# A change to a kernel

A Trainium2 kernel in raw Bass. Each change is traced through the code before it is run; then its result is given, and at the end why.

## The inputs

From the reference program:

~~~python
D_MODEL = 1024
BATCH = 1
SEQ = 256
DEPTH = 1
N_META = 16
D_MIX = D_MODEL
D_HYENA = D_MIX // 2
D_HGRN = D_MIX - D_HYENA
HYENA_ORDER = 2
SHORT_CONV = 3
FILTER_EMB = 33
FILTER_BANDS = (FILTER_EMB - 1) // 2
FILTER_HIDDEN = 64
DECAY_TARGET = 1e-2
FAST_DECAY_PCT = 0.3
SLOW_DECAY_PCT = 1.5
HGRN_HEAD_DIM = 128
HGRN_HEADS = D_HGRN // HGRN_HEAD_DIM
CHUNK = 64
N_GROUPS = 8
EXPERTS_PER_GROUP = 8
N_EXPERTS = N_GROUPS * EXPERTS_PER_GROUP
TOP_K = 2
D_EXPERT = D_MODEL // 2
MOE_BLOCK = 128
D_HYENA_PROJ = (HYENA_ORDER + 1) * D_HYENA
D_HGRN_PROJ = 5 * D_HGRN
D_IN_PROJ = D_HYENA_PROJ + D_HGRN_PROJ
EPS = 1e-6
DEPTH_2 = 2
N_MEM = 256
N_BRANCH = 5
BRANCH_WIDTH = D_MODEL // 2
N_HEADS = 4
HEAD_DIM = BRANCH_WIDTH // N_HEADS
SB_BLOCK = 128
GMLP_BLOCK = 128
GM_GROUPS = 4
CONV_WIDTH = 4
ROPE_BASE = 10000.0
_first_inputs = second_inputs
_narrow_inputs = second_inputs
_drawn_inputs = setup_inputs
def setup_inputs(seed=0):
    out = dict(first_inputs(seed))
    for name, value in second_inputs(seed + 1).items():
        if name != "x":
            out[name + "_2"] = value
    return out
def setup_inputs(seed=0):
    import zlib
    import numpy as np
    out = dict(_drawn_inputs(seed))
    spreads = {}
    factors = {'lb_bwd': 4.615,
     'b_fgate_2': 26.088,
     'hgrn_norm': 3.975,
     'filt_freq': 3.375,
     'hyena_norm': 2.772,
     'norm_ffn': 3.011}
    for name, (base, spread) in spreads.items():
        noise = np.random.default_rng([zlib.crc32(name.encode()), seed]).standard_normal(out[name].shape)
        drawn = base * np.exp(spread * noise) if base else spread * noise
        out[name] = jnp.asarray(drawn.astype(out[name].dtype))
    for name, factor in factors.items():
        out[name] = (out[name] * factor).astype(out[name].dtype)
    return out
~~~

## The kernel

This version passes the check below. Parts that the changes do not touch are left out, as marked.

~~~python
import math
from contextlib import ExitStack
import numpy as np
import concourse.bass as bass
from concourse import mybir
F32 = mybir.dt.float32
I32 = mybir.dt.int32
ALU = mybir.AluOpType
ACT = mybir.ActivationFunctionType
AX = mybir.AxisListType.X
P = 128
D = 1024
KD = D // P
# ... lines 14 to 27 left out
NE, NG, EPG = 64, 8, 8
# ... lines 29 to 163 left out
def layer_params(a, l):
# ... lines 165 to 167 left out
    c.add("mem_norm", cols(a["mem_norm_2"][l]))
# ... lines 169 to 175 left out
        self.eng, self.sem, self.base, self.n = eng, sem, 0, 0
# ... lines 177 to 179 left out
    def link(self, ins):
        self.tick(ins)
        self.eng.wait_ge(self.sem, self.base + self.n)
# ... lines 183 to 187 left out
    def __init__(self, arena, at=0):
        self.arena, self.at = arena, at
# ... lines 190 to 204 left out
def norm_rstd(act, chain, out, total, width, eps, done):
    chain.link(act.activation(out, total, ACT.Ln, bias=eps, scale=1.0 / width))
    act.activation(out, out, ACT.Exp, scale=-0.5).then_inc(done, 1)
def build_program(nc, d, spot):
    with ExitStack() as ctx:
        named = {}
        def sem(name):
            if name not in named:
                named[name] = nc.alloc_semaphore(name)
            return named[name]
        ring = ctx.enter_context(nc.sbuf_tensor("ring", [P, RING, WSLOT], F32))
        arena = ctx.enter_context(nc.sbuf_tensor("arena", [P, SHARED_W], F32))
# ... lines 217 to 367 left out
        def P2(l, name, i=0, rows=P, row=0):
            at, w = spot["layer"][name]
            return param2[row:row + rows, l * w_param2 + at + i:l * w_param2 + at + i + 1]
# ... lines 371 to 400 left out
        def layers_pe(pe):
            for plan in plans:
# ... lines 403 to 407 left out
                def strip(name, s, lhs=an):
# ... lines 409 to 419 left out
                def on_tokens(name, m, lhs=an):
# ... lines 421 to 430 left out
                def project(name, lhs=an):
# ... lines 432 to 442 left out
                last = pe.matmul(ps[:, 3, 0:SEQ], ones, an[:, 0, :], start=True, stop=True)
# ... lines 444 to 521 left out
                for k in range(KD // 2):
                    for half in range(2):
                        for gate in range(2):
                            at = FG * (2 * half + gate)
                            last = pe.matmul(ps[at:at + FG, 2, 0:SEQ], w_if[:, 2 * k + half, FG * gate:FG * (gate + 1)], an[:, 2 * k + half, :],
# ... lines 527 to 586 left out
                for p in range(PAIRS):
# ... lines 588 to 594 left out
                    for k in range(KD):
                        last = pe.matmul(ps[:, j % 2, 0:SEQ], t[:, k, :], an[:, k, :], start=(k == 0), stop=(k == KD - 1))
# ... lines 597 to 620 left out
        def layers_act(act):
# ... lines 622 to 624 left out
            for plan in plans:
# ... lines 626 to 628 left out
                def take(name, i, dst, scale=None):
# ... lines 630 to 632 left out
                    if name == "sb_v":
                        scale = pre_col[:, i:i + 1]
                    ins = act.copy(dst, src) if scale is None else act.mul(dst, src, scale)
                    ins.then_inc(sem(f"job_out{j % 2}"), 1)
                def exp_neg(name, i):
                    j = job(name, i)
                    job_done(act, j)
                    act.activation(esig[:, j % 2, :], ps[:, j % 2, 0:SEQ], ACT.Exp, scale=-1.0).then_inc(sem("jexp"), 1)
                if l == 0:
                    for k in range(KD):
                        act.activation(an[:, k, :], x_tok[:, k, :], ACT.Square, scale=P1("norm_final", k)).then_inc(sem("sq_pre"), 1)
                        act.activation(post_sq[:, k, :], x_tok[:, k, :], ACT.Square).then_inc(sem("sq_last"), 1)
                else:
                    for k in range(KD):
                        act.wait_ge(sem("x_out"), (l - 1) * KD + k + 1)
                        act.mul(x_gain[:, k, :], x_tok[:, k, :], P2(l, "norm_pre", k)).then_inc(sem("x_gain"), 1)
                        act.activation(an[:, k, :], x_tok[:, k, :], ACT.Square).then_inc(sem("sq_pre"), 1)
# ... lines 650 to 661 left out
                for m in range(2):
                    j = job("gm_v", m)
                    job_done(act, j)
                    ins = act.activation(gm_v[:, m, :], ps[:, bank_of("gm_v", j), :], ACT.Gelu_apprx_tanh, scale=pre_col[:, m:m + 1])
# ... lines 666 to 673 left out
                act.activation(gm_mv[:, :, 1], gm_mv[:, :, 1], ACT.Exp, scale=-0.5).then_inc(sem("gm_r"), 1)
                for i in range(4):
                    take("sb_k", i, sb_k[:, i, :])
                def sb_softplus(hd):
# ... lines 678 to 683 left out
                    link(act.activation(sb_sp, sb_sp, ACT.Exp, scale=-1.0))
# ... lines 685 to 695 left out
                def xa_exp(hd):
                    w("xa_max", NH, hd + 1)
                    for st in range(2):
                        act.activation(xa_l[:, hd % 2, st, :], ps[:, 2 + hd % 2, st * SEQ:(st + 1) * SEQ], ACT.Exp, scale=SCALE,
# ... lines 700 to 712 left out
                act.activation(wide_flat, ml_qk, ACT.Exp, scale=-1.0).then_inc(sem("ml_qke"), 1)
# ... lines 714 to 716 left out
                act.activation(wide_flat, wide_flat, ACT.Exp, scale=-1.0).then_inc(sem("ml_qks"), 1)
                w("mg_x", 1, 1)
                link(act.activation(ml_g[0:4, 2, :], ml_g[0:4, 1, :], ACT.Abs))
                link(act.activation(ml_g[0:4, 2, :], ml_g[0:4, 2, :], ACT.Exp, scale=-1.0))
                act.activation(ml_g[0:4, 2, :], ml_g[0:4, 2, :], ACT.Ln, bias=ones[0:4, 0:1]).then_inc(sem("mg_l"), 1)
                take("ml_v", 1, ml_v[:, 1, :])
                for i in range(4):
                    j = job("ml_o", i)
                    job_done(act, j)
                    act.activation(ml_o[:, i, :], ps[:, j % 2, 0:SEQ], ACT.Exp, scale=-1.0).then_inc(sem(f"job_out{j % 2}"), 1)
# ... lines 727 to 751 left out
                def head_rstd(tag, at):
                    w(f"{tag}_var", 1, 1)
                    link(act.activation(xr(hn_r), ps[:, at:at + 2, :].rearrange("p a b -> p (a b)"), ACT.Ln, bias=eps))
                    act.activation(xr(hn_r), xr(hn_r), ACT.Exp, scale=-0.5).then_inc(sem(f"{tag}_r"), 1)
# ... lines 756 to 772 left out
                for p in range(PAIRS):
# ... lines 774 to 780 left out
                    act.activation(esig[:, p % 2, :], ps[:, j % 2, 0:SEQ], ACT.Exp, scale=-1.0).then_inc(sem(f"job_out{j % 2}"), 1)
# ... lines 782 to 790 left out
        def layers_dve(dve):
# ... lines 792 to 794 left out
            for plan in plans:
# ... lines 796 to 798 left out
                def gate(name, i, dst):
# ... lines 800 to 806 left out
                    link(dve.reciprocal(e, e))
# ... lines 808 to 810 left out
                if l == 0:
                    for k in range(KD):
                        dve.tensor_scalar(x_gain[:, k, :], x_tok[:, k, :], P1("norm_final", k), P2(l, "norm_pre", k), ALU.mult, ALU.mult).then_inc(sem("x_gain"), 1)
# ... lines 814 to 818 left out
                for k in range(1, KD):
                    w("sq_pre", KD, k + 1)
                    ins = dve.tensor_tensor(an[:, 0, :], an[:, 0, :], an[:, k, :], ALU.add)
# ... lines 822 to 825 left out
                if l == 0:
                    dve.scalar_tensor_tensor(an[:, 0, :], post_sq[:, 0, :], EPS, an[:, 0, :], ALU.mult, ALU.add).then_inc(sem("pre_sum"), 1)
                w("pre_r", 1, 1)
                for k in range(KD):
                    dve.tensor_tensor(an[:, k, :], x_gain[:, k, :], rstd[:, 0:SEQ], ALU.mult).then_inc(sem("pre_n"), 1)
# ... lines 831 to 874 left out
                def xa_max(hd):
                    w("xl_ps", NH, hd + 1)
                    mx = xa_s[:, 2 * hd, 0:2]
                    link(dve.tensor_reduce(mx, ps[:, 2 + hd % 2, :].rearrange("p (s m) -> p s m", s=2), AX, ALU.max))
                    dve.tensor_scalar(mx, mx, -SCALE, None, ALU.mult).then_inc(sem("xa_max"), 1)
                def xa_share(hd):
                    w("xa_e", 2 * NH, 2 * hd + 2)
                    sm = xa_s[:, 2 * hd + 1, 0:2]
                    link(dve.reciprocal(sm, sm))
                    p_ = xa_l[:, hd % 2]
                    dve.tensor_tensor(p_, p_, sm.unsqueeze(2).to_broadcast([P, 2, SEQ]), ALU.mult).then_inc(sem("xa_p"), 1)
                def convolve(name, hd):
# ... lines 887 to 889 left out
                    link(dve.tensor_scalar(dst, wide[:, i, 0:SEQ], P2(l, tap, hd), None, ALU.mult))
                    for t in range(1, 4):
                        ins = dve.scalar_tensor_tensor(dst, wide[:, i, t:t + SEQ], P2(l, tap, 4 * t + hd), dst, ALU.mult, ALU.add)
# ... lines 893 to 917 left out
                dve.nop().then_inc(sem("ml_qk"), 1)
                def centre_values(name, v, sums, done):
                    for m in range(2):
                        evacuated(dve, job(name, m))
                        heads = v[:, m, :].rearrange("p (h n) -> p h n", h=NH)
                        link(dve.tensor_reduce(sums[:, m, :], heads, AX, ALU.add))
# ... lines 924 to 927 left out
                tick(dve.tensor_scalar(g0, ps[0:4, 2, 0:SEQ], P2(l, "b_i", rows=4), None, ALU.add))
                link(dve.tensor_scalar(g1, ps[FG:FG + 4, 2, 0:SEQ], P2(l, "b_f", rows=4, row=FG), None, ALU.add))
# ... lines 930 to 957 left out
                for hd in range(NH):
# ... lines 959 to 964 left out
                    link(dve.reciprocal(r, r))
# ... lines 966 to 996 left out
                for p in range(PAIRS):
# ... lines 998 to 1002 left out
                    link(dve.reciprocal(e, e))
# ... lines 1004 to 1009 left out
                    else:
                        dve.nop().then_inc(sem("merged"), 1)
# ... lines 1012 to 1026 left out
                for k in range(0, KD, 2):
                    tick(dve.scalar_tensor_tensor(post[:, k, :], post[:, k, :], P2(l, "norm_post", k), rstd[:, 0:SEQ], ALU.mult, ALU.mult))
                    link(dve.scalar_tensor_tensor(post[:, k + 1, :], post[:, k + 1, :], P2(l, "norm_post", k + 1), rstd[:, 0:SEQ], ALU.mult, ALU.mult))
# ... lines 1030 to 1054 left out
        xn = e1.take(2, D)
        e1.take(2, NG + NE)
        pick = e1.take(2, NE)
# ... lines 1058 to 1060 left out
        onehot = e1.take(2, P)
# ... lines 1062 to 1075 left out
        mem_first = spectra[:, 2, :, :].rearrange("p a b -> p (a b)").rearrange("p (a b) -> p a b", b=SEQ)
# ... lines 1077 to 1079 left out
        an = a[:, :, 0:SEQ]
# ... lines 1081 to 1092 left out
        def _(sp):
# ... lines 1094 to 1125 left out
            sp.wait_ge(sem("mem_t1"), KD)
# ... lines 1127 to 1149 left out
        def _(pe):
# ... lines 1151 to 1319 left out
                if hd >= 1 and not bwd:
                    pe.wait_ge(sem("head"), hd)
                for c in range(NCH):
                    last = pe.matmul(ps[:, out, c * CHH:(c + 1) * CHH], vt[c][0:CHH, hd * P:(hd + 1) * P],
                                     sc_m[0:CHH, b, c * CHH:(c + 1) * CHH], start=(c == 0 and not bwd), stop=False, skip_group_check=True)
                    if c != (NCH - 1 if bwd else 0):
                        i = c if bwd else c - 1
                        last = pe.matmul(ps[:, out, c * CHH:(c + 1) * CHH], states[:, b, i * P:(i + 1) * P],
                                         f_q[:, b, c * CHH:(c + 1) * CHH], start=False, stop=False, skip_group_check=True)
                last.then_inc(sem("scan_ps"), 1)
                if it == 5:
                    late_evacuated(pe, 29)
                    head_sum(0)
                    head_sum(1)
            w_out = [weights(STRIPS + n) for n in range(KD)]
            pe.wait_ge(sem("mixed_hy"), 4)
            pe.wait_ge(sem("mixed_hg"), NH - 1)
            for n in range(4):
                for k in range(KD - 1):
                    pe.matmul(ps[:, 4 + n // 2, n % 2 * SEQ:(n % 2 + 1) * SEQ], w_out[n][:, k, :], mixed(k),
                              start=(k == 0 and n % 2 == 0), stop=False, skip_group_check=True)
                if n == 0:
                    head_sum(NH - 1)
            pe.wait_ge(sem("mixed_hg"), NH)
            pe.sem_inc(sem("unit_free"), 4)
            for n in range(4):
                pe.matmul(ps[:, 4 + n // 2, n % 2 * SEQ:(n % 2 + 1) * SEQ], w_out[n][:, KD - 1, :], mixed(KD - 1),
                          start=False, stop=(n % 2 == 1), skip_group_check=True).then_inc(sem("strip"), 1)
            def route(c):
                pe.wait_ge(sem("gained"), c + 1)
                for tt in range(2):
                    last = pe.matmul(ps[:, 2, tt * (NG + NE):(tt + 1) * (NG + NE)], an[:, c, tt * P:(tt + 1) * P], router[:, c, :],
                                     start=(c == 0 and tt == 0), stop=(c == KD - 1), skip_group_check=True)
                if c == KD - 1:
                    last.then_inc(sem("logits_ps"), 1)
                for tt in range(2):
                    last = pe.transpose(ps[:, (3, 6, 4, 5)[c // 4 * 2 + tt], c % 4 * P:(c % 4 + 1) * P], an[:, c, tt * P:(tt + 1) * P], ident)
                    if c % 4 == 3:
                        last.then_inc(sem("xn_ps"), 1)
                pe.wait_ge(sem("sq_ffn"), c + 1)
                for tt in range(2):
                    last = pe.matmul(ps[:, 7, tt:tt + 1], out_sq[:, c, tt * P:(tt + 1) * P], ones[:, 0:1],
                                     start=(c == 0 and tt == 0), stop=(c == KD - 1), skip_group_check=True)
                if c == KD - 1:
                    last.then_inc(sem("ss_ffn"), 1)
            for n in range(4, KD):
                if n >= 6:
                    job_evacuated(pe, WOVEN + n - 2)
                for k in range(KD):
                    last = pe.matmul(ps[:, n % 2, 0:SEQ], w_out[n][:, k, :], mixed(k), start=(k == 0), stop=(k == KD - 1))
                last.then_inc(sem("strip"), 1)
                if n == 5:
                    pe.wait_ge(sem("in_router"), 16)
                    pe.wait_ge(sem("rstd_mem"), 1)
                    for c in range(4):
                        route(c)
                if n == 6:
                    route(4)
                if n == 7:
                    for c in range(5, KD):
                        route(c)
                    pe.sem_inc(sem("unit_free"), 2)
            pe.wait_ge(sem("chosen"), 1)
            pe.wait_ge(sem("tok_col"), 1)
            pe.matmul(ps[:, 7, 0:NE], C("before"), chosen[:, 0, :], start=True, stop=True)
            pe.matmul(ps[:, 7, NE:2 * NE], ones, chosen[:, 0, :], start=True, stop=False)
            pe.matmul(ps[:, 7, NE:2 * NE], C("before"), chosen[:, 1, :], start=False, stop=True)
            pe.matmul(ps[:, 7, 2 * NE:3 * NE], ones, chosen[:, 0, :], start=True, stop=False)
            pe.matmul(ps[:, 7, 2 * NE:3 * NE], ones, chosen[:, 1, :], start=False, stop=True).then_inc(sem("slots_ps"), 1)
            def scatter(it, q):
                pe.wait_ge(sem("y_slot"), 4 * it + q + 1)
                for k in (2 * q, 2 * q + 1):
                    last = pe.matmul(ps[:, 4 + q, (k % 2) * SEQ:(k % 2 + 1) * SEQ], y_slot[:, k * P:(k + 1) * P], back,
# ... lines 1393 to 1406 stand in the diff
                for v in range(8):
                    s = (v + 2) % RING
                    if v in (0, 2):
                        pe.wait_ge(sem("xg"), 2 * it + 1 + v // 2)
                    pe.wait_ge(sem(f"w2_in{s}"), it * 32 + (v // RING + 1) * 16)
                    w = ring[:, s, :].rearrange("p (k e n) -> p k e n", k=2, n=FE)
                    for k in range(2):
                        for e in range(GRP):
                            last = pe.matmul(ps[CAP * e:CAP * (e + 1), v // 4, :], xg[:, (v % 4) * 2 + k, CAP * e:CAP * (e + 1)],
                                             w[:, k, e, :], start=(v % 4 == 0 and k == 0), stop=(v % 4 == 3 and k == 1))
                    last.then_inc(sem("unit_free"), 1)
                    if v == 3 and mem_job is not None:
                        l, n = mem_job // (NH + 2), mem_job % (NH + 2)
                        pe.wait_ge(sem("in_mem_w"), 32 if l == 0 else 48 if n < NH else 64)
                        pe.wait_ge(sem(f"mem_t{l}"), KD)
                        tokens = an if l else mem_t0
                        t = mem_w[n // NH].rearrange("p (s k m) -> p s k m", s=4, k=KD)
                        for k in range(KD):
                            if n < NH:
                                last = pe.matmul(ps[:, 6, 0:SEQ], t[:, n, k, :], tokens[:, k, :], start=(k == 0), stop=(k == KD - 1))
                            else:
                                m = n - NH
                                last = pe.matmul(ps[:, 6, :], tokens[:, k, m * P:(m + 1) * P], t[:, :, k, :], start=(k == 0), stop=(k == KD - 1))
                        last.then_inc(sem("mem_ps"), 1)
                pe.wait_ge(sem("mid"), it + 1)
                if mem_job is not None:
                    pe.wait_ge(sem("mem_kv"), mem_job + 1)
                for c in range(FE // P):
                    last = pe.transpose(ps[:, 6, c * P:(c + 1) * P], mid[:, c * P:(c + 1) * P], ident)
                last.then_inc(sem("mid_ps"), 1)
                pe.wait_ge(sem("mid_t"), it + 1)
                for v in range(8, 12):
                    s = (v + 2) % RING
                    if v > 8:
                        scatter(it, v - 9)
                    pe.wait_ge(sem(f"w2_in{s}"), it * 32 + (v // RING + 1) * 16)
                    w = ring[:, s, :].rearrange("p (c e n) -> p c e n", c=4, n=SEQ)
                    q = v - 8
                    for c in range(4):
                        for e in range(GRP):
                            last = pe.matmul(ps[CAP * e:CAP * (e + 1), 2 + q % 2, 0:SEQ], mid_t[:, c, CAP * e:CAP * (e + 1)],
                                             w[:, c, e, :], start=(c == 0), stop=(c == 3))
                    last.then_inc(sem("unit_free"), 1)
                scatter(it, 3)
            for it in range(PEELED):
                expert_group(it, it)
            pe.wait_ge(sem("rounds"), 1)
            n_rounds = pe.value_load(rounds[0:1, 0:1], min_val=1, max_val=SEQ // CAP)
            with pe.Fori(PEELED, n_rounds * NGRP) as it:
                expert_group(it)
        @block.scalar
        def _(act):
            ac = Chain(act, sem("act_chain"))
            act.preload_act_table_set(LN_EXP)
            for k in range(KD):
                if k % 4 == 0:
                    act.wait_ge(sem(f"in_h{k // 4}"), 16)
                act.activation(a[:, k, :], h[:, k, :], ACT.Square).then_inc(sem("squares"), 1)
            act.wait_ge(sem("ss_mix"), 1)
            norm_rstd(act, ac, rstd, ps[:, 3, 0:T], D, eps_early, sem("rstd_mix"))
            act.wait_ge(sem("hid_arg"), 1)
            act.activation(hid[0:64, :], hid[0:64, :], ACT.Sin).then_inc(sem("hid_act"), 1)
            def log_forget(it):
                hd, bwd, b = it // 2, it % 2, it % 2
                act.activation(f_rel[:, b, :], hg[:, 4 + 4 * bwd + hd, :], ACT.Ln, bias=lb[:, bwd, 0, hd:hd + 1],
                               scale=lb[:, bwd, 1, hd:hd + 1]).then_inc(sem("log_f"), 1)
            def scan_exp(it):
                b = it % 2
                act.wait_ge(sem("cum"), it + 1)
                act.activation(f_q[:, b, :], f_rel[:, b, :], ACT.Exp).then_inc(sem("scan_exp"), 1)
                act.activation(f_kk[:, b, :], f_rel[:, b, :], ACT.Exp, scale=-1.0).then_inc(sem("scan_exp"), 1)
                act.activation(decay[:, b, :], decay[:, b, :], ACT.Exp).then_inc(sem("scan_exp"), 1)
            act.wait_ge(sem("hid_arg"), 2)
            act.activation(hid[0:64, :], hid[0:64, :], ACT.Sin).then_inc(sem("hid_act"), 1)
            act.wait_ge(sem("in_const"), 16)
            for n in range(RAW, WOVEN + 1):
# ... lines 1483 to 1507 left out
                else:
                    act.activation(sig[:, n % 2, :], strip_at(n), ACT.Exp, scale=-1.0).then_inc(sem("strip_exp"), 1)
            for c in range(NCH):
                act.wait_ge(sem("vt_ps"), c + 1)
                act.copy(vt[c][0:CHH, :], ps[0:CHH, 6 + c % 2, :]).then_inc(sem("vt"), 1)
            def head_squares(hd):
                act.wait_ge(sem("head"), hd + 1)
                act.activation(head_sq[:, hd, :], hg[:, 4 + hd, META:T], ACT.Square).then_inc(sem("sq_head"), 1)
            def head_rstd(hd):
                act.wait_ge(sem("ss_head"), hd + 1)
                bank, half = HEAD_SUMS[hd]
                norm_rstd(act, ac, head_sq[:, hd, :], ps[:, bank, half * SEQ:(half + 1) * SEQ], P, eps, sem("rstd_head"))
            def between(it, i):
                kind, n = BETWEEN[2 * it + i]
                if kind != "strip":
                    return
                j = strip_of(n)
                act.wait_ge(sem("strip"), n + 1)
                if j < HY:
                    act.wait_ge(sem("convolved"), j - 3)
                    act.copy(padded[:, j % 4, 1:T + 1], ps[:, 3, 0:T]).then_inc(sem("late_out"), 1)
                else:
                    c = j - 28
                    if c >= 2:
                        act.wait_ge(sem("gate"), c - 1)
                    act.activation(sig[:, c % 2, :], ps[:, 3, 0:T], ACT.Exp, scale=-1.0).then_inc(sem("late_out"), 1)
                    act.copy(hg[:, 16 + c, :], ps[:, 3, 0:T]).then_inc(sem("late_out"), 1)
            act.wait_ge(sem("strip_out0"), WOVEN // 2)
            act.wait_ge(sem("strip_out1"), WOVEN // 2)
            for it in range(2 * NH):
                if it < 2 * NH - 1:
                    log_forget(it + 1)
                act.wait_ge(sem("keys_ps"), it + 1)
                if it >= 1:
                    act.wait_ge(sem("state_ps"), it)
                act.copy(xr(kd_t[0:CHH]), ps[0:CHH, 7, 0:(NCH - 1) * P]).then_inc(sem("keys_t"), 1)
                between(it, 0)
                if it < 2 * NH - 1:
                    scan_exp(it + 1)
                if it in (2, 4, 6):
                    head_squares(it // 2 - 1)
                if it == 4:
                    act.wait_ge(sem("yf"), 6)
                    act.dma_start(xr(mem_first), d["mem"]).then_inc(sem("in_mem"), 16)
                    act.dma_start(xr(router), d["router"]).then_inc(sem("in_router"), 16)
                if it >= 6:
                    act.wait_ge(sem("in_mem"), 16)
                    act.activation(mem_sq[it - 6], mem_first[:, 4 * (it - 6):4 * (it - 5), :], ACT.Square).then_inc(sem("sq_mem"), 1)
                if it == 6:
                    act.wait_ge(sem("ss_head"), 2)
                    head_rstd(0)
                    head_rstd(1)
                    act.wait_ge(sem("z"), 12)
                    act.activation(hyena_sq, conv[:, 0:4, META:T], ACT.Square).then_inc(sem("sq_hy"), 1)
                between(it, 1)
            act.wait_ge(sem("ss_head"), 3)
            act.wait_ge(sem("ss_hy"), 1)
            norm_rstd(act, ac, rstd[:, 0:SEQ], ps[:, 2, 0:SEQ], HALF, eps, sem("rstd_hy"))
            head_rstd(2)
            head_squares(NH - 1)
            head_rstd(NH - 1)
            act.wait_ge(sem("mixed_hg"), NH)
            act.wait_ge(sem("mixed_hy"), NH)
            act.wait_ge(sem("ss_mem"), 1)
            norm_rstd(act, ac, hn_mem, ps[:, 7, 0:SEQ], D, eps, sem("rstd_mem"))
            for c in range(KD):
                for k in range(2 * c - 8, 2 * c - 6) if c >= 4 else ():
                    act.wait_ge(sem("mem_hat"), c - 3)
                    act.activation(mem_t0[:, k, :], mem_first[:, k, :], ACT.Copy, scale=P2(0, "mem_norm", k)).then_inc(sem("mem_t0"), 1)
                job_evacuated(act, WOVEN + c)
                act.activation(out_sq[:, c, :], x_tok[:, c, :], ACT.Square).then_inc(sem("sq_ffn"), 1)
            act.wait_ge(sem("ss_ffn"), 1)
            norm_rstd(act, ac, tok_col, ps[:, 7, 0:2], D, eps, sem("tok_col"))
            act.wait_ge(sem("tok_col"), 1)
            for n, bank in enumerate((3, 6, 4, 5)):
# ... lines 1583 to 1594 stand in the diff
                act.wait_ge(sem("unit_free"), it * 12 + 6 + 4)
                act.activation(gate_e, ps[:, 0, :], ACT.Exp, scale=-1.0).then_inc(sem("gate_exp"), 1)
                if mem_job is not None:
                    act.wait_ge(sem("mem_ps"), mem_job + 1)
                    l, n = mem_job // (NH + 2), mem_job % (NH + 2)
                    if n < NH:
                        act.copy((mem_k0, mem_k1)[l][:, n, :], ps[:, 6, 0:SEQ]).then_inc(sem("mem_kv"), 1)
                    else:
                        act.copy((mem_v0, mem_v1)[l][:, n - NH, :], ps[:, 6, :]).then_inc(sem("mem_kv"), 1)
                act.wait_ge(sem("mid_ps"), it + 1)
                act.copy(xr(mid_t), ps[:, 6, :]).then_inc(sem("mid_t"), 1)
            for it in range(PEELED):
                expert_group(it, it)
            act.wait_ge(sem("rounds"), 1)
            n_rounds = act.value_load(rounds[0:1, 0:1], min_val=1, max_val=SEQ // CAP)
            with act.Fori(PEELED, n_rounds * NGRP) as it:
                expert_group(it)
        @block.vector
        def _(dve):
            vc = Chain(dve, sem("dve_chain"))
            link, tick = vc.link, vc.tick
            dve.memset(padded[:, :, 0:1], 0.0)
            dve.memset(padded[:, :, T + 1:T + 2], 0.0).then_inc(sem("edges"), 1)
            def short_conv(j):
                if j < LEAD:
                    job_evacuated(dve, j)
                else:
                    late_evacuated(dve, WOVEN + j - LEAD)
                src = padded[:, j % 4, :]
                y = conv[:, j, :]
                link(dve.tensor_scalar(y, src[:, 0:T], P1("conv_w", j), P1("conv_b", j), ALU.mult, ALU.add))
                link(dve.scalar_tensor_tensor(y, src[:, 1:T + 1], P1("conv_w", HY + j), y, ALU.mult, ALU.add))
                dve.scalar_tensor_tensor(y, src[:, 2:T + 2], P1("conv_w", 2 * HY + j), y, ALU.mult, ALU.add).then_inc(sem("convolved"), 1)
                if j < 4:
                    dve.wait_ge(sem("convolved"), j + 1)
                    dve.nop().then_inc(sem("z"), 1)
            def filter_angle(i):
                dve.wait_ge(sem("hid"), i + 1)
                ph, wr = hid[0:64, :], wrap[0:64, :]
                link(dve.tensor_scalar(ph, ps[0:64, 2, 0:T], P1(f"filt_b{i + 1}", rows=64), P1("filt_freq", rows=64), ALU.add, ALU.mult))
                link(dve.tensor_scalar(wr, ph, 0.5 / math.pi, MAGIC, ALU.mult, ALU.add))
                link(dve.tensor_scalar(wr, wr, -MAGIC, None, ALU.add))
                link(dve.scalar_tensor_tensor(ph, wr, -TWO_PI_HI, ph, ALU.mult, ALU.add))
                link(dve.scalar_tensor_tensor(ph, wr, -TWO_PI_LO, ph, ALU.mult, ALU.add))
                dve.tensor_scalar(ph, ph, math.pi * (1 - 1e-7), -math.pi * (1 - 1e-7), ALU.min, ALU.max).then_inc(sem("hid_arg"), 1)
            def take_raw(j):
                dve.wait_ge(sem("strip"), j + 1)
                dve.tensor_tensor(padded[:, j, 1:T + 1], strip_at(j), rstd, ALU.mult).then_inc(sem(f"strip_out{j % 2}"), 1)
            tick(dve.memset(ones_early, 1.0))
            link(dve.memset(eps_early, EPS))
            dve.wait_ge(sem("in_param1"), 16)
            for k in range(KD):
                if k % 4 == 0:
                    dve.wait_ge(sem(f"in_h{k // 4}"), 16)
                dve.tensor_scalar(gained[:, k, :], h[:, k, :], P1("norm_mix", k), None, ALU.mult).then_inc(sem("gained_mix"), 1)
            for k in range(1, KD):
                dve.wait_ge(sem("squares"), k + 1)
                ins = dve.tensor_tensor(sum_sq, a[:, 0, :] if k == 1 else sum_sq, a[:, k, :], ALU.add)
                if k < KD - 1:
                    link(ins)
                else:
                    ins.then_inc(sem("sq_mix"), 1)
            filter_angle(0)
            dve.wait_ge(sem("rstd_mix"), 1)
            take_raw(0)
            take_raw(1)
            dve.wait_ge(sem("sq_mix"), 1)
            dve.wait_ge(sem("gained_mix"), KD)
            for k in range(KD):
                dve.tensor_tensor(a[:, k, :], gained[:, k, :], rstd, ALU.mult).then_inc(sem("normed_mix"), 1)
            take_raw(2)
            filter_angle(1)
            take_raw(3)
            dve.wait_ge(sem("in_w3"), 32)
# ... lines 1669 to 1700 left out
            dve.nop().then_inc(sem("rope_arg"), 1)
# ... lines 1702 to 1705 left out
            link(dve.reciprocal(lb[:, :, 0, :], lb[:, :, 1, :]))
# ... lines 1707 to 1745 left out
            def gate_strip(n):
# ... lines 1747 to 1752 left out
                if 16 <= j < 24:
                    dve.reciprocal(y, e).then_inc(out, 1)
                else:
                    link(dve.reciprocal(e, e))
# ... lines 1757 to 1793 left out
            def between(it, i):
# ... lines 1795 to 1799 left out
                elif kind == "strip":
# ... lines 1801 to 1804 left out
                    link(dve.reciprocal(e, e))
# ... lines 1806 to 1822 left out
                chunks = range(NCH - 2, -1, -1) if it % 2 else range(NCH - 1)
                for n, i in enumerate(chunks):
                    if n == 0:
                        link(dve.tensor_scalar(st[:, i, :], u[:, i, :], dec[:, i:i + 1], None, ALU.mult))
                    else:
                        link(dve.tensor_tensor(st[:, i, :], st[:, chunks[n - 1], :], u[:, i, :], ALU.add))
                        ins = dve.tensor_scalar(st[:, i, :], st[:, i, :], dec[:, i:i + 1], None, ALU.mult)
                        if n < NCH - 2:
                            link(ins)
                        else:
                            ins.then_inc(sem("state"), 1)
                if it < 2 * NH - 1:
                    scan_inputs(it + 1)
                between(it, 1)
                if it == 6:
                    head_scale(0)
                    head_scale(1)
            dve.wait_ge(sem("gate"), NH)
            dve.wait_ge(sem("z"), 12)
            dve.wait_ge(sem("rstd_hy"), 1)
            for c in range(4):
                dve.scalar_tensor_tensor(conv[:, c, META:T], conv[:, c, META:T], P1("hyena_norm", c), rstd[:, 0:SEQ], ALU.mult, ALU.mult).then_inc(sem("mixed_hy"), 1)
            save_head(2 * NH - 1)
            head_scale(2)
            head_scale(NH - 1)
            for c in range(KD):
                dve.wait_ge(sem("strip"), STRIPS + ((c | 1) if c < 4 else c) + 1)
                out = ps[:, 4 + c // 2, c % 2 * SEQ:(c % 2 + 1) * SEQ] if c < 4 else ps[:, c % 2, 0:SEQ]
                dve.tensor_tensor(h[:, c, META:T], h[:, c, META:T], out, ALU.add).then_inc(sem(f"strip_out{c % 2}"), 1)
                job_evacuated(dve, WOVEN + c)
                dve.tensor_scalar(an[:, c, :], x_tok[:, c, :], P1("norm_ffn", c), None, ALU.mult).then_inc(sem("gained"), 1)
                if c == 3:
                    dve.wait_ge(sem("rstd_mem"), 1)
                    dve.wait_ge(sem("in_mem"), 16)
                    dve.wait_ge(sem("in_param2"), 16 * LAYERS)
                if 3 <= c < 7:
                    m = mem_first[:, 2 * c - 6:2 * c - 4, :]
                    dve.tensor_tensor(m, m, hn_mem.unsqueeze(1).to_broadcast([P, 2, SEQ]), ALU.mult).then_inc(sem("mem_hat"), 1)
            def sm(i, n=8):
                return small[:, 2 * i:2 * i + 2, 0:n]
            def bc(v, n):
                return v.to_broadcast([P, 2, n])
            def first_of(below, hot):
                link(dve.scalar_tensor_tensor(t1, below, 0.0, eight, ALU.is_ge, ALU.mult))
                link(dve.tensor_reduce(first, t1, AX, ALU.min))
                link(dve.tensor_tensor(hot, t1, bc(first, 8), ALU.is_equal))
            eight = C("eight").unsqueeze(1).to_broadcast([P, 2, 8])
            g_below, g_hot, e_sel, e1_hot, e2_hot, t1, e2_below = (sm(i) for i in (2, 3, 4, 5, 6, 8, 9))
            g_max, e1_max, second, first = (sm(i, 1) for i in (0, 1, 7, 10))
            total, w1, w2 = small[:, 22:24, 0:1], small[:, 22:24, 1:2], small[:, 22:24, 2:3]
            dve.wait_ge(sem("logits_ps"), 1)
            logits = ps[:, 2, 0:2 * (NG + NE)].rearrange("p (t n) -> p t n", t=2)
            lg, le = logits[:, :, 0:NG], logits[:, :, NG:NG + NE]
            link(dve.tensor_reduce(g_max, lg, AX, ALU.max))
            link(dve.tensor_tensor(g_below, lg, bc(g_max, 8), ALU.subtract))
            first_of(g_below, g_hot)
            link(dve.tensor_tensor(pick.rearrange("p t (g e) -> p t g e", g=NG), le.rearrange("p t (g e) -> p t g e", g=NG),
                                   g_hot.unsqueeze(3).to_broadcast([P, 2, NG, EPG]), ALU.mult))
            for tt in range(2):
                (link if tt else tick)(dve.tensor_reduce(e_sel[:, tt, :], pick[:, tt, :].rearrange("p (g e) -> p e g", g=NG), AX, ALU.add))
            link(dve.tensor_reduce(e1_max, e_sel, AX, ALU.max))
            link(dve.tensor_tensor(e_sel, e_sel, bc(e1_max, 8), ALU.subtract))
            first_of(e_sel, e1_hot)
            link(dve.scalar_tensor_tensor(e_sel, e1_hot, -BIG, e_sel, ALU.mult, ALU.add))
            link(dve.tensor_reduce(second, e_sel, AX, ALU.max))
            dve.tensor_tensor(e2_below, e_sel, bc(second, 8), ALU.subtract).then_inc(sem("route_arg"), 1)
            dve.wait_ge(sem("route_arg"), 1)
            first_of(e2_below, e2_hot)
            def spread(out, per_expert):
                for tt in range(2):
                    ins = dve.tensor_tensor(out[:, tt, :].rearrange("p (g e) -> p g e", g=NG), g_hot[:, tt, :].unsqueeze(2).to_broadcast([P, NG, EPG]),
                                            per_expert[:, tt, :].unsqueeze(1).to_broadcast([P, NG, EPG]), ALU.mult)
                    (link if tt else tick)(ins)
# ... lines 1896 to 1911 stand in the diff
            slots = C("slots").unsqueeze(1).to_broadcast([P, GRP, CAP])
            def hot(tt):
                return onehot[:, tt, :].rearrange("p (e s) -> p e s", e=GRP)
            def of_group(v, tt, g):
                return v[:, tt, bass.ds(g * GRP, GRP)].unsqueeze(2).to_broadcast([P, GRP, CAP])
# ... lines 1917 to 1922 stand in the diff
            link(dve.tensor_scalar(first[:, 0, :], first[:, 0, :], 1.0 / CAP, 0.5 - 0.5 / CAP, ALU.mult, ALU.add))
            link(dve.tensor_scalar(first[:, 0, :], first[:, 0, :], MAGIC, -MAGIC, ALU.add, ALU.add))
            dve.tensor_copy(rounds[:, 0:1], first[:, 0, :]).then_inc(sem("rounds"), 1)
            dve.wait_ge(sem("rounds"), 1)
            n_rounds = dve.value_load(rounds[0:1, 0:1], min_val=1, max_val=SEQ // CAP)
            mc = Chain(dve, sem("expert_chain"))
            per = 4
            with dve.Fori(0, n_rounds) as r:
                with dve.Fori(0, NGRP) as g:
                    it = dve.snap(r * NGRP + g)
                    following = dve.snap((g + 1) % NGRP)
                    mc.turn(it, per, 0)
                    dve.wait_ge(sem("gather_ps"), it + 1)
                    for j in range(2):
                        dve.tensor_copy(xr(xg[:, 4 * j:4 * j + 4, :]), ps[:, 4 + j, :]).then_inc(sem("xg"), 1)
                    for tt in range(2):
                        mc.tick(dve.scalar_tensor_tensor(hot(tt), slots, C("turn")[:, bass.ds(g, 1)], of_group(slot_of, tt, following), ALU.add, ALU.is_equal))
                    dve.wait_ge(mc.sem, mc.base + mc.n)
                    dve.wait_ge(sem("back_ps"), it + 1)
                    for tt in range(2):
                        ins = dve.tensor_tensor(weighted[:, tt, :].rearrange("p (e s) -> p e s", e=GRP), hot(tt), of_group(pick, tt, following), ALU.mult)
                    ins.then_inc(sem("onehot"), 1)
                    dve.wait_ge(sem("gate_exp"), it + 1)
                    mc.link(dve.tensor_scalar(gate_e, gate_e, 1.0, None, ALU.add))
                    mc.link(dve.reciprocal(gate_e, gate_e))
                    dve.tensor_tensor(gate_e, ps[:, 0, :], gate_e, ALU.mult).then_inc(sem("gated"), 1)
                    dve.wait_ge(sem("gated"), it + 1)
                    dve.wait_ge(sem("unit_free"), it * 12 + 6 + 8)
                    dve.tensor_tensor(mid, gate_e, ps[:, 1, :], ALU.mult).then_inc(sem("mid"), 1)
                    dve.wait_ge(sem("back"), it + 1)
                    def add_quarter(q):
                        dve.wait_ge(sem("scatter_ps"), it * 4 + q + 1)
                        dve.tensor_tensor(x_tok[:, 2 * q:2 * q + 2, :], x_tok[:, 2 * q:2 * q + 2, :], ps[:, 4 + q, :].rearrange("p (k t) -> p k t", k=2),
                                          ALU.add).then_inc(sem("scattered"), 1)
                    for q in range(4):
                        dve.wait_ge(sem("unit_free"), it * 12 + 6 + 9 + q)
                        dve.tensor_copy(y_slot[:, q * SEQ:(q + 1) * SEQ], ps[:, 2 + q % 2, 0:SEQ]).then_inc(sem("y_slot"), 1)
                        if q >= 1:
                            add_quarter(q - 1)
                    add_quarter(3)
                    dve.wait_ge(sem("scattered"), it * 4 + 4)
                    mc.end_turn(per)
                dve.tensor_scalar(xr(slot_of), xr(slot_of), -float(CAP), None, ALU.add).then_inc(sem("round_end"), 1)
                dve.wait_ge(sem("round_end"), r + 1)
        block_one.close()
        nc.clear_and_free_semaphores(list(named.values()))
        named.clear()
        nc.all_engine_barrier()
        with nc.Block() as block:
            @block.sync
            def _(sp):
                layers_sync(sp)
            @block.tensor
            def _(pe):
                layers_pe(pe)
            @block.scalar
            def _(act):
                layers_act(act)
            @block.vector
            def _(dve):
                layers_dve(dve)
INPUTS = ["const", "fourier", "features", "param1", "filt_w1", "filt_w2", "filt_w3", "h", "w_first", "router",
          "w_experts", "w_mem", "positions", "mem", "w_layers", "param2", "late", "w_if", "gm_ws", "gm_rows"]
def strips(w):
    w = np.asarray(w)
    n = w.shape[1] // P
    return w.reshape(KD, P, n, P).transpose(2, 1, 0, 3).reshape(n, P, KD * P)
def units(s):
    return s.reshape(-1, 4, P, KD * P).transpose(0, 2, 1, 3).reshape(-1, P, WSLOT)
def expert_units(gate, up, down):
    out = np.empty((NGRP, 12, P, WSLOT), np.float32)
    for i, w in enumerate((gate, up)):
        out[:, 4 * i:4 * i + 4] = np.asarray(w).reshape(NGRP, GRP, 4, 2, P, FE).transpose(0, 2, 4, 3, 1, 5).reshape(NGRP, 4, P, WSLOT)
    out[:, 8:] = np.asarray(down).reshape(NGRP, GRP, 4, P, 4, SEQ).transpose(0, 4, 3, 2, 1, 5).reshape(NGRP, 4, P, WSLOT)
# ... lines 1997 to 2062 left out
~~~

## The check

Each version is built for the chip and then run in the instruction-level simulator with its race detector on. The run must end, and the outputs must be finite and agree with the reference within bounds. A version can fail by a data race, a semaphore race, a deadlock, NaN or inf, wrong values, a read of memory that it has not written, or a refusal by the build. The simulator fills memory that was never written with NaN and refuses most reads of bytes that still belong to an earlier tile.

## Change 1, to the kernel above

~~~diff
--- before.py
+++ after.py
@@ -1393,14 +1393,19 @@
                                      start=True, stop=True)
                 last.then_inc(sem("scatter_ps"), 1)
             def expert_group(it, mem_job=None):
-                pe.wait_ge(sem("onehot"), it + 1)
-                if mem_job != 0:
+                if mem_job == 0:
+                    pe.wait_ge(sem("xn"), 4)
+                    pe.wait_ge(sem("first_hot"), 1)
+                else:
+                    pe.wait_ge(sem("onehot"), it + 1)
                     pe.wait_ge(sem("scattered"), 4 * it)
                 for k in range(KD):
                     for tt in range(2):
                         last = pe.matmul(ps[:, 4 + k // 4, (k % 4) * P:(k % 4 + 1) * P], xn[:, tt, k * P:(k + 1) * P],
                                          onehot[:, tt, :], start=(tt == 0), stop=(tt == 1))
                 last.then_inc(sem("gather_ps"), 1)
+                if mem_job == 0:
+                    pe.wait_ge(sem("onehot"), 1)
                 for tt in range(2):
                     last = pe.transpose(ps[:, 7, tt * P:(tt + 1) * P], weighted[:, tt, :], ident)
                 last.then_inc(sem("back_ps"), 1)
@@ -1583,12 +1588,12 @@
                 tt, half = n % 2, n // 2
                 act.wait_ge(sem("xn_ps"), n + 1)
                 act.activation(xn[:, tt, half * 512:(half + 1) * 512], ps[:, bank, :], ACT.Copy, scale=tok_col[:, tt:tt + 1]).then_inc(sem("xn"), 1)
-            for k in range(KD):
-                act.activation(an[:, k, :], mem_first[:, k, :], ACT.Copy, scale=P2(1, "mem_norm", k)).then_inc(sem("mem_t1"), 1)
             act.wait_ge(sem("route_arg"), 1)
             for tt in range(2):
                 act.activation(small[:, 4 + tt, 0:8], small[:, 4 + tt, 0:8], ACT.Exp, scale=tok_col[:, tt:tt + 1]).then_inc(sem("route_exp"), 1)
                 act.activation(small[:, 14 + tt, 0:1], small[:, 14 + tt, 0:1], ACT.Exp, scale=tok_col[:, tt:tt + 1]).then_inc(sem("route_exp"), 1)
+            for k in range(KD):
+                act.activation(an[:, k, :], mem_first[:, k, :], ACT.Copy, scale=P2(1, "mem_norm", k)).then_inc(sem("mem_t1"), 1)
             def expert_group(it, mem_job=None):
                 act.wait_ge(sem("back_ps"), it + 1)
                 act.copy(back, ps[:, 7, 0:SEQ]).then_inc(sem("back"), 1)
@@ -1896,16 +1901,6 @@
             link(dve.tensor_tensor(t1, e1_hot, e2_hot, ALU.add))
             spread(chosen, t1)
             dve.nop().then_inc(sem("chosen"), 1)
-            dve.wait_ge(sem("route_exp"), 4)
-            link(dve.tensor_reduce(total, sm(2), AX, ALU.add))
-            link(dve.tensor_scalar(w1, second, 1.0, None, ALU.add))
-            link(dve.tensor_tensor(w1, w1, total, ALU.mult))
-            link(dve.reciprocal(w1, w1))
-            link(dve.tensor_tensor(w2, w1, second, ALU.mult))
-            link(dve.tensor_tensor(e1_hot, e1_hot, bc(w1, 8), ALU.mult))
-            link(dve.tensor_tensor(e2_hot, e2_hot, bc(w2, 8), ALU.mult))
-            link(dve.tensor_tensor(e1_hot, e1_hot, e2_hot, ALU.add))
-            spread(pick, e1_hot)
             dve.wait_ge(sem("slots_ps"), 1)
             link(dve.scalar_tensor_tensor(xr(slot_of), ps[:, 7, 0:2 * NE], 1.0, xr(chosen), ALU.add, ALU.mult))
             link(dve.tensor_scalar(xr(slot_of), xr(slot_of), -1.0, None, ALU.add))
@@ -1917,6 +1912,17 @@
             tick(dve.tensor_reduce(first[:, 0, :], ps[:, 7, 2 * NE:3 * NE], AX, ALU.max))
             for tt in range(2):
                 (link if tt else tick)(dve.tensor_tensor(hot(tt), slots, of_group(slot_of, tt, 0), ALU.is_equal))
+            dve.nop().then_inc(sem("first_hot"), 1)
+            dve.wait_ge(sem("route_exp"), 4)
+            link(dve.tensor_reduce(total, sm(2), AX, ALU.add))
+            link(dve.tensor_scalar(w1, second, 1.0, None, ALU.add))
+            link(dve.tensor_tensor(w1, w1, total, ALU.mult))
+            link(dve.reciprocal(w1, w1))
+            link(dve.tensor_tensor(w2, w1, second, ALU.mult))
+            link(dve.tensor_tensor(e1_hot, e1_hot, bc(w1, 8), ALU.mult))
+            link(dve.tensor_tensor(e2_hot, e2_hot, bc(w2, 8), ALU.mult))
+            link(dve.tensor_tensor(e1_hot, e1_hot, e2_hot, ALU.add))
+            spread(pick, e1_hot)
             for tt in range(2):
                 ins = dve.tensor_tensor(weighted[:, tt, :].rearrange("p (e s) -> p e s", e=GRP), hot(tt), of_group(pick, tt, 0), ALU.mult)
             ins.then_inc(sem("onehot"), 1)
~~~

### Trace

1. The diff in order.
 - PE `expert_group`: with `mem_job == 0` the entry wait becomes `xn >= 4` and `first_hot >= 1`; `onehot >= 1` moves behind the gather. This touches banks 4, 5, 7 and `xn`, `onehot`, `weighted`.
 - ACT: the eight `mem_t1` activations (`mem_first` to `an`) move behind the four `route_exp` activations.
 - DVE: the weight block (`route_exp` wait, `total`, `w1`, `w2`, `spread(pick, e1_hot)`) leaves its place before `slots_ps`.
 - DVE: it returns after the two `hot(tt)` writes, preceded by a `nop` that increments `first_hot`.

2. Does `first_hot` mean that `onehot` has landed? The lines are `tick(dve.tensor_reduce(first[:, 0, :]...))`, then `hot(0)` with `tick`, then `hot(1)` with `link`. `link` ticks and waits for `base + n`, so the wait covers all three. The `nop` comes after that wait. The Trainium skill's PSUM page warns that an increment on a nop is no completion signal for in-flight work; here none of the needed writes is in flight any more. Both halves are complete.

3. Gather inputs and banks. For it=0, k=0..3 write bank 4 and k=4..7 write bank 5, 128 columns each. The last ACT accesses to those banks are the xn copies from `(3, 6, 4, 5)`: n=2 reads bank 4, n=3 bank 5, each incrementing `xn`. `xn >= 4` therefore covers both the bank release and all of `xn` (tt 0 and 1, both halves). DVE's strip reads of banks 4 and 5 precede the transposes, through `gained` and the `strip_out` waits. The next DVE access is the `xg` copy, behind `gather_ps >= 1`. No collision remains.

4. Bank 7. DVE reads `ps[:, 7, 0:2*NE]` and `2*NE:3*NE` after `slots_ps`. The PE transposes overwrite 0:256 of bank 7 only after `onehot >= 1`, incremented by the second `weighted` write, behind those linked reads. `weighted[0]` and `[1]` both precede it on DVE, whose queue is strict FIFO.

5. Could `onehot` be overwritten under the early gather? DVE rewrites it in the loop only after `gather_ps >= it + 1`. Before that, DVE only reads it for `weighted`, beside PE's read. This closes.

6. Do the moved DVE operands survive? `first = sm(10)` is `small` rows 20:22; `total`, `w1`, `w2` are row 22:24, columns 0, 1, 2; `second` is row 14, `sm(2)` rows 4:6. The moved block leaves `first` alone, and the rounds arithmetic reads it later. `e1_hot` and `g_hot` are not rewritten by slot or hot code. `spread(pick, ...)` ends in `link`, so `pick` is complete before `weighted` reads it.

7. Deadlock? ACT now waits `route_arg` before `mem_t1`, and sync waits `mem_t1 >= 8`. `route_arg` needs `logits_ps`, issued at c=7 by PE before the last `xn_ps`, which ACT waited for already. DVE needs nothing of sync on the way from logits to `route_arg`. PE's `slots_ps` needs `chosen` and `tok_col`, both earlier. DVE's `route_exp >= 4` needs ACT activations that wait only for `route_arg`. No cycle appears; sync's hidden lines can be delayed only.

8. What did the old `route_exp` wait also order? It put `mem_t1` before DVE's `slot_of`, `hot`, `weighted` and the first `xg`. Now `mem_t1` may still read `mem_first` and write `an` then. ACT runs `mem_t1` before `back`, so DVE writes after `back` or `gate_exp` stay ordered. `an` must hold layer-1 tokens for PE's later `mem_t1`-guarded jobs, so it cannot share with the expert buffers. For `mem_first`, a view of `spectra[:, 2]`, a sharing with `onehot`, `weighted` or `xg` would be a race; those allocations are left out, and nothing printed shows one. `pick` and `chosen` were already written beside `mem_t1`.

9. `an` itself: ACT overwrites it after `xn_ps >= 4`, so PE's transposes and router matmuls, completing in order, have read it. `mem_first` is fully scaled by `mem_hat >= 4` at c=7.

10. Counts: `onehot` still reaches 1 once before the loop; `first_hot` has one increment and one waiter; later groups keep `it + 1` and `4 * it`.

11. Weighing: no certain fault is found. The riskiest access is the early gather on banks 4 and 5, closed by `pe.wait_ge(sem("xn"), 4)` with the linked `first_hot`. The residue is the unseen placement of DVE buffers against `mem_first`. The forecast is a pass.

Verdict before the run: it passes the check (chance of passing: 85 in 100).

### Result

The version passed the check.

## Why change 1 passed

A near version failed with a data race:

~~~text
RaceCondition: Single-core race (core 0)
READ(arena) without proper synchronization with prior op WRITE(arena) which is Activation instruction #140, but this READ is only synchronized with Activation instructions through #139.
Prior Instruction I-4104 : ACT Activation wait:S[xn_ps]>=1 out=[dt.float32@arena_set+7002:[[28300, 128], [1, 512]]] in=[dt.float32@ps_set+1536:[[4096, 128], [1, 512]], 0, dt.float32@arena_set+6358:[[28300, 128], [1, 1]], 0] func=ActivationFunctionType.Copy  update:S[xn]++1
[cut]
~~~

From that version to this one:

~~~diff
--- before.py
+++ after.py
@@ -1395,4 +1395,5 @@
             def expert_group(it, mem_job=None):
                 if mem_job == 0:
+                    pe.wait_ge(sem("xn"), 4)
                     pe.wait_ge(sem("first_hot"), 1)
                 else:
~~~

The easiest place to break is the early gather, which reads `xn[:, tt, k * P:(k + 1) * P]`, written by ScalarE. In the earlier kernel `onehot` came after DVE's `dve.wait_ge(sem("route_exp"), 4)`. ACT issues those four activations after the four `xn` copies and its queue is strict FIFO, so that one wait also covered `xn`.

The change moves the `route_exp` wait below the `first_hot` nop. `first_hot` follows only `slots_ps`, hence `chosen` and `tok_col`, and none of these waits for an `xn` copy. `pe.wait_ge(sem("xn"), 4)` restores the lost order, and it also orders ACT's reads of banks 4 and 5 (copies n = 2 and 3) before the gather writes there.

The near version differs by that line alone. Its message names a write, I-4104, which waits `S[xn_ps]>=1`, reads `ps_set+1536` (bank 3) and increments `xn`: the first `xn` copy, Activation #140. The reader is cut off, likely PE's gather. "Only synchronized with Activation instructions through #139" fits `tok_col`, whose `Exp` is the activation just before that copy.

The deciding rule comes from the code and the message: each producer of a cross-engine read needs a wait that covers it, direct or through a chain.

On a chip. No chip run of this version is shown, and a pass in the simulator leaves that open.

The trace in hindsight. The forecast was right. Step 3 decided it: `xn >= 4` covers all of `xn` and frees banks 4 and 5, and step 11 named it the riskiest access. The trace did not say that the removed order had run through `route_exp`; step 8 tied that wait only to `mem_t1`.

Step 6 has a false number: "`second` is row 14". It is `sm(7)`, rows 14:16, and ACT's two activations write rows 14 and 15. The conclusion there stands.

Step 8 says that the allocations of `onehot`, `weighted` and `xg` are left out, which is false for the first: `onehot = e1.take(2, P)` is printed. The start of `e1`, the place of `spectra` and the lines for `weighted` and `xg` are not, so whether `mem_first` shares bytes with them stays open from the text; the clean run under the race detector reported no such race. Step 7's remark on sync rested on left-out lines, and the run ended.

To carry over. When a consumer is moved ahead of a wait, list every producer that wait covered through engine order, and check that each buffer read early has its own wait or another chain to its writer.
